# A change to a kernel

A Trainium2 kernel in raw Bass. Each change is traced through the code before it is run; then its result is given, and at the end why.

## The inputs

From the reference program:

~~~python
D_MODEL = 1024
BATCH = 1
SEQ = 1024
DEPTH = 2
DEC_BATCH = 8
DEC_SEQ = 1
PAST_LEN = 1024
PAGE_SIZE = 128
N_EVEN = (DEPTH + 1) // 2
N_ODD = DEPTH // 2
EPS = 1e-6
DN_HEADS = 4
DN_DK = 128
DN_DV = 128
DN_CONV = 4
DN_CHUNK = 64
SW_HEADS = 8
SW_KV_HEADS = 2
SW_GROUP = SW_HEADS // SW_KV_HEADS
SW_HD = 64
WINDOW = 128
GLA_HEADS = 4
GLA_DK = 128
GLA_DV = 256
GLA_RANK = 16
GLA_TAU = 16.0
GLA_CHUNK = 64
D_FF = 4 * D_MODEL
DN_QK = DN_HEADS * DN_DK
DN_V = DN_HEADS * DN_DV
DN_CONV_CH = 2 * DN_QK + DN_V
SW_Q = SW_HEADS * SW_HD
SW_KV = SW_KV_HEADS * SW_HD
EVEN_IN = DN_CONV_CH + DN_V + 2 * DN_HEADS + SW_Q + 2 * SW_KV
EVEN_MIX = DN_V + SW_Q
GLA_QK = GLA_HEADS * GLA_DK
GLA_V = GLA_HEADS * GLA_DV
ODD_IN = 2 * GLA_QK + 2 * GLA_V + GLA_RANK
kernel_name = "hybrid_deltanet_swa_gla_step"
_drawn_inputs = setup_inputs
def setup_inputs(seed: int = 0) -> dict:
    key = jax.random.key(seed)
    ks = iter(jax.random.split(key, 32))
    nrm = lambda shape, s: jax.random.normal(next(ks), shape, jnp.float32) * s
    return {
        "x_prompt": nrm((BATCH, SEQ, D_MODEL), 1.0),
        "x_sample": nrm((DEC_BATCH, DEC_SEQ, D_MODEL), 1.0),
        "state_dn": nrm((N_EVEN, DEC_BATCH, DN_HEADS, DN_DK, DN_DV), 0.1),
        "state_dn_conv": nrm((N_EVEN, DEC_BATCH, DN_CONV - 1, DN_CONV_CH), 1.0),
        "cache_swa_k": nrm((N_EVEN, DEC_BATCH, WINDOW, SW_KV_HEADS, SW_HD), 1.0),
        "cache_swa_v": nrm((N_EVEN, DEC_BATCH, WINDOW, SW_KV_HEADS, SW_HD), 1.0),
        "state_gla": nrm((N_ODD, DEC_BATCH, GLA_HEADS, GLA_DK, GLA_DV), 0.3),
        "norm_mix": 1.0 + nrm((DEPTH, D_MODEL), 0.02),
        "norm_mlp": 1.0 + nrm((DEPTH, D_MODEL), 0.02),
        "norm_final": 1.0 + nrm((D_MODEL,), 0.02),
        "even_w_in": nrm((N_EVEN, D_MODEL, EVEN_IN), D_MODEL ** -0.5),
        "dn_conv_w": nrm((N_EVEN, DN_CONV, DN_CONV_CH), DN_CONV ** -0.5),
        "dn_a_log": jnp.log(jax.random.uniform(next(ks), (N_EVEN, DN_HEADS), jnp.float32, 1.0, 16.0)),
        "dn_dt_bias": nrm((N_EVEN, DN_HEADS), 0.1),
        "dn_norm": 1.0 + nrm((N_EVEN, DN_DV), 0.02),
        "sw_sinks": nrm((N_EVEN, SW_HEADS), 0.5),
        "even_w_out": nrm((N_EVEN, EVEN_MIX, D_MODEL), EVEN_MIX ** -0.5),
        "gla_w_in": nrm((N_ODD, D_MODEL, ODD_IN), D_MODEL ** -0.5),
        "gla_w_gate_up": nrm((N_ODD, GLA_RANK, GLA_QK), GLA_RANK ** -0.5),
        "gla_b_gate": nrm((N_ODD, GLA_QK), 0.1),
        "gla_norm": 1.0 + nrm((N_ODD, GLA_DV), 0.02),
        "gla_w_out": nrm((N_ODD, GLA_V, D_MODEL), GLA_V ** -0.5),
        "mlp_w_up": nrm((DEPTH, D_MODEL, D_FF), D_MODEL ** -0.5),
        "mlp_w_down": nrm((DEPTH, D_FF, D_MODEL), D_FF ** -0.5),
    }
def setup_inputs(seed=0):
    import zlib
    import numpy as np
    out = dict(_drawn_inputs(seed))
    spreads = {}
    factors = {'norm_final': 8.147,
     'dn_norm': 5.963,
     'sw_sinks': 5.642,
     'gla_norm': 26.822,
     'norm_mlp': 2.699}
    for name, (base, spread) in spreads.items():
        noise = np.random.default_rng([zlib.crc32(name.encode()), seed]).standard_normal(out[name].shape)
        drawn = base * np.exp(spread * noise) if base else spread * noise
        out[name] = __import__('jax').numpy.asarray(drawn.astype(out[name].dtype))
    for name, factor in factors.items():
        out[name] = (out[name] * factor).astype(out[name].dtype)
    return out
~~~

## The kernel

This version passes the check below. Parts that the changes do not touch are left out, as marked.

~~~python
import concourse.bass as bass
from concourse import mybir
from contextlib import ExitStack
from dataclasses import dataclass
F32 = mybir.dt.float32
F32R = mybir.dt.float32r
U32 = mybir.dt.uint32
ALU = mybir.AluOpType
ACT = mybir.ActivationFunctionType
AX = mybir.AxisListType
P = 128
D = 1024
# ... lines 13 to 17 left out
HEADS = 4
# ... lines 19 to 30 left out
LEVELS = 7
TOP = LEVELS - 2
# ... lines 33 to 49 left out
class Half:
# ... lines 51 to 56 left out
        self.blocks = range(index * NB // 2, (index + 1) * NB // 2)
# ... lines 58 to 62 left out
    def cols(self, i):
        return slice(i * self.width, (i + 1) * self.width)
FIRST, SECOND = Half(0, 0), Half(1, DEC)
# ... lines 66 to 68 left out
        self.sem, self.names = sem, names.split()
        self.place = {name: i + 1 for i, name in enumerate(self.names)}
        self.given = 0
    def at(self, turn, name):
        return turn * len(self.names) + self.place[name]
# ... lines 74 to 113 left out
    def new_norm(half, vcol, lowers=True):
# ... lines 115 to 149 left out
    def output(half, layer, sums=-1):
# ... lines 151 to 176 left out
    for half, norm in zip(HALVES, firsts):
# ... lines 178 to 195 left out
    c.before = {}
# ... lines 197 to 212 left out
def make(nc, es, ins, outs):
# ... lines 214 to 216 left out
    def at(name, shape, offset, dt=F32):
        return nc.alloc_sbuf_tensor_at(name, shape, dt, offset=offset)
# ... lines 219 to 222 left out
    c.at, c.sem = at, sem
    c.counted = {}
    def marks(name, names):
        if name not in c.counted:
            c.counted[name] = Marks(sem(name), names)
        return c.counted[name]
    c.marks = marks
# ... lines 230 to 245 left out
    c.level_masks, c.causal = take("level_masks", [P, TOP, P]), take("causal", [P, P])
    c.block_masks, c.block_eye = take("block_masks", [P, TOP, BLK]), take("block_eye", [P, BLK])
# ... lines 248 to 255 left out
    for half in HALVES:
# ... lines 257 to 263 left out
    c.ps = es.enter_context(nc.psum_tensor("ps", [P, 8, 512], F32))
# ... lines 265 to 293 left out
    bank = 2 * ((tile.g if g is None else g) % 2)
    half = tile.half
# ... lines 296 to 301 left out
def weave(c, dense, mixers):
    turn = {"phase": 0, "step": 0}
    at, owed = -1, 0
    def step():
        phase, own = mixers[turn["phase"]]
        next(own, None)
        pace = phase.paces[turn["step"]]
        turn["step"] += 1
        if turn["step"] == len(phase.paces):
# ... lines 311 to 329 left out
    at = c.slot_at["b"](0)
# ... lines 331 to 338 left out
def setup_sync(c, sp):
# ... lines 340 to 342 left out
    for k in range(KT):
        cols = slice(k * P, (k + 1) * P)
        sp.dma_start(c.rows[:, 0:NB // 2, cols], prompt[:, 0:NB // 2, cols]).then_inc(c.prompt_in[k], 16)
# ... lines 346 to 376 left out
def masks_gpsimd(c, pool):
# ... lines 378 to 389 left out
    for level in range(1, TOP):
# ... lines 391 to 412 left out
        last = c.nc.tensor.transpose(c.ps[:, 4 + k % 4, b * P:(b + 1) * P], c.rows[:, b, k * P:(k + 1) * P], c.ident[:])
# ... lines 414 to 448 left out
    last = len(c.keeps) - 1
# ... lines 450 to 453 left out
def split_lower(c, eng, ops, tile):
# ... lines 455 to 458 left out
    ops.tensor_tensor(c.w_lo[:, slot], c.w_raw[:, slot], c.w_hi[:, slot].bitcast(F32), ALU.subtract
# ... lines 460 to 503 left out
def dense_tensor(c, pe):
    t = c.nc.tensor
    prev = None
    for item in c.plan:
# ... lines 508 to 514 left out
        half, g = item.half, item.g
        from_x = item.kind in ("conv", "proj", "up")
        hi, lo = (c.act_hi, c.act_lo) if from_x else (c.op_hi[half.name], c.op_lo[half.name])
        bank, slot = 2 * (g % 2), g % 2
        for k in range(KT):
# ... lines 520 to 538 left out
            for n, (w, x) in enumerate(((c.w_hi, hi), (c.w_hi, lo), (c.w_lo, hi))):
                for i in range(half.pieces):
                    last = t.matmul(c.ps[:, bank + i, 0:half.width], w[:, slot, k, :], x[:, k, half.cols(i)],
# ... lines 542 to 553 left out
def sum_squares(c, pe, norm, g):
    half = c.norm_half[norm]
    pe.wait_ge(c.evac_done, g)
    pe.wait_ge(c.added, KT * (norm + 1))
    for i in range(half.pieces):
        last = c.nc.tensor.matmul(c.ps[:, 2 * ((g + 1) % 2) + i, 0:half.width], c.ones[:], sums_buffer(c, norm)[:, half.cols(i)],
# ... lines 560 to 562 left out
    half = c.norm_half[norm]
    bank = 2 * ((g + 1) % 2)
# ... lines 565 to 572 left out
    half = c.norm_half[norm]
# ... lines 574 to 649 left out
def dense_gpsimd(c, pool):
    g = c.nc.gpsimd
    prev = None
    def add_square(norm, k):
# ... lines 654 to 660 left out
        else:
            pool.wait_ge(c.added, KT * norm + k)
            g.tensor_tensor(sums_buffer(c, norm)[:, 0:n], sums_buffer(c, norm)[:, 0:n], sq, ALU.add).then_inc(c.added, 1)
# ... lines 664 to 679 left out
def dense_vector(c, dve):
    v = c.nc.vector
    prev = None
    def lower(norm, k, x):
# ... lines 684 to 686 left out
        v.scalar_tensor_tensor(out=c.act_lo[:, k, 0:n], in0=x, scalar=c.vcols[:, w:w + 1],
                               in1=c.act_hi[:, k, 0:n].bitcast(F32), op0=ALU.mult, op1=ALU.subtract
                               ).then_inc(c.lower, 1)
    for item in c.plan:
# ... lines 691 to 702 left out
        for k in range(KT):
# ... lines 704 to 717 left out
            if k == 3 and prev and prev.kind == "up":
                dve.wait_ge(c.hid_upper, prev.hidden + 1)
                v.tensor_tensor(c.op_lo[prev.half.name][:, prev.t, :], c.h[:, prev.t % 2, 0:prev.half.n],
                                c.op_hi[prev.half.name][:, prev.t, :].bitcast(F32), ALU.subtract
# ... lines 722 to 726 left out
def take_product(c, dve, tile):
    v = c.nc.vector
    half, n = tile.half, tile.half.n
# ... lines 730 to 733 left out
    if tile.kind in ("out", "down"):
# ... lines 735 to 739 left out
        v.tensor_tensor(x, x, product, ALU.add).then_inc(c.evac_done, 1)
# ... lines 741 to 773 left out
def conv_vector(c, dve, tile, part):
    v = c.nc.vector
    half, t = tile.half, tile.t
# ... lines 777 to 793 left out
    v.scalar_tensor_tensor(out=o[:, 0:m0], in0=u[:, i:i + m0], scalar=w(i), in1=o[:, 0:m0], op0=ALU.mult, op1=ALU.add
                           ).then_inc(c.conved, 1)
    if half is SECOND:
        past = c.buf_cols[:, t, :].rearrange("p (b i) -> p i b", i=HALO)[:, i, :]
        v.scalar_tensor_tensor(out=o[:, m0:], in0=past, scalar=w(i), in1=o[:, m0:], op0=ALU.mult, op1=ALU.add
# ... lines 799 to 811 left out
class SecondRows(Phase):
    opens = "rows_b"
    def __init__(self, c):
        self.c, self.need = c, 1
        self.T = c.marks("late_turned", "x0 x1 x2 x3 x4 x5 x6 x7 s b")
        self.S = c.marks("late_placed", "x0 x1 x2 x3 x4 x5 x6 x7 s b")
        self.paces = [3] * 10
    def tensor(self, pe):
        c, t, S = self.c, self.c.nc.tensor, self.S
# ... lines 821 to 866 left out
        self.marks, self.turn = marks, turn
    def __call__(self, name):
        return self.marks.done(self.turn, name)
    def at(self, name):
        return self.marks.sem, self.marks.at(self.turn, name)
class DeltaGates(Phase):
    def __init__(self, c, half, area, need):
        self.c, self.half, self.need = c, half, need
        n = half.n
        self.y, self.t1, self.mask = area("gate_in", [8, n]), area("gate_tmp", [8, n]), area("chunk_mask", [8, n])
        self.sq, self.r = area("unit_squares", [P, HEADS, n]), area("unit_factor", [P, n])
        turn = half.index
        self.T = Turn(c.marks("unit_by_tensor", "sum0 " + " ".join(f"wide{i}" for i in range(HEADS)) + " sum1 "
                              + " ".join(f"wide{i + HEADS}" for i in range(HEADS))), turn)
# ... lines 881 to 887 stand in the diff
    def over(self, eng):
        eng.wait_ge(*self.T.at("wide7"))
        eng.wait_ge(*self.S.at("e1"))
        eng.wait_ge(*self.V.at("u7"))
    def sync(self, sp):
        rows = self.c.proj[self.half.name][:, T_AB, :]
        for _ in range(4):
# ... lines 895 to 900 left out
        c, g, half = self.c, self.c.nc.gpsimd, self.half
# ... lines 902 to 918 left out
    def tensor(self, pe):
        c, t, half = self.c, self.c.nc.tensor, self.half
# ... lines 921 to 924 left out
        for group in range(2):
# ... lines 926 to 930 left out
            for n in range(half.pieces):
                for h, blk in enumerate(BLOCKS):
                    last = t.matmul(c.ps[blk, 4 + n, 0:half.width], c.ones[:, blk], self.sq[:, h, half.cols(n)],
# ... lines 934 to 938 left out
            for turn in range(half.pieces):
# ... lines 940 to 943 left out
                for n in range(half.pieces):
                    for i in members:
                        blk = BLOCKS[i % HEADS]
                        one = c.ident[blk, blk.start:blk.start + 1].to_broadcast([P // 4, P])
                        last = t.matmul(c.ps[:, self.bank(i) + n, 0:half.width], one, self.r[blk, half.cols(n)], start=True,
# ... lines 949 to 958 left out
        c, half, bank = self.c, self.half, self.bank(i)
        return c.ps[:, bank, 0:half.width] if half.pieces == 1 else c.ps[:, bank:bank + 2, 0:half.width]
    def scalar(self, act):
        c, a, half = self.c, self.c.nc.scalar.activation, self.half
# ... lines 963 to 987 left out
    def vector(self, dve):
        c, v, half = self.c, self.c.nc.vector, self.half
# ... lines 990 to 999 left out
        v.tensor_scalar(y[:], rows[0:8], gs[:, 0:1], gs[:, 1:2], ALU.mult, ALU.add).then_inc(*self.V("y"))
# ... lines 1001 to 1006 left out
        v.scalar_tensor_tensor(out=y[:], in0=y[:], scalar=0.0, in1=t1[:], op0=ALU.max, op1=ALU.add
# ... lines 1008 to 1012 left out
        v.tensor_tensor_scan(rows[0:8], self.mask[:], y[:], 0.0, ALU.mult, ALU.add).then_inc(*self.V("sum"))
# ... lines 1014 to 1029 left out
def per_head(cols):
    return cols.unsqueeze(2).to_broadcast([P, HEADS, P])
# ... lines 1032 to 1044 left out
class Delta(Phase):
    def __init__(self, c, half, area):
        self.c, self.half, self.need = c, half, 0
# ... lines 1048 to 1050 left out
        (self.dec, self.qeg, self.mt, self.kdc, self.vb, self.past, self.vnw, self.tt, self.att) = (buf(n) for n in names)
        self.bb = self.past
        self.ms = area("level_parts", [P, TOP - 1, HEADS, BLK])
        self.md, self.xs = area("m_blocks", [P, HEADS, BLK]), area("x", [P, HEADS, BLK])
        self.tb = area("inv_blocks", [P, 2, HEADS, BLK])
        self.x_top, self.tn = area("x_top", [P, HEADS, RUN]), area("inv_first", [P, HEADS, RUN])
        self.cols, self.ecols = area("cols", [P, 2 * HEADS]), area("exp_cols", [P, 2 * HEADS])
        self.rest = area("chunk_rest", [P, HEADS])
        self.beg, self.el = area("beta_decay", [P, HEADS]), area("chunk_decay", [P, HEADS])
        levels = range(1, LEVELS)
        self.T = c.marks("delta_by_tensor", "cols g beta kk qk kn vn " + " ".join(f"x{n} y{n}" for n in levels)
# ... lines 1062 to 1069 stand in the diff
        else:
            block = [6, 8, 4] + [4, 2] * (LEVELS - 1) + [2, 2, 4]
        self.paces = block * len(half.blocks)
    def over(self, eng):
        b = self.half.blocks[-1]
        eng.wait_ge(self.T.sem, self.T.end(b))
        eng.wait_ge(self.S.sem, self.S.end(b))
        eng.wait_ge(self.V.sem, self.V.end(b))
    def gpsimd(self, pool):
        c, g, half = self.c, self.c.nc.gpsimd, self.half
# ... lines 1080 to 1085 left out
    def tensor(self, pe):
        c, t, half = self.c, self.c.nc.tensor, self.half
        S, V = self.S, self.V
        proj = c.proj[half.name]
        A, B, C, E = (heads(c.ps[:, n, :]) for n in range(4, 8))
# ... lines 1091 to 1093 left out
        def products(out, left, right):
            for h in range(HEADS):
                last = t.matmul(out[:, h], left[:, h], right[:, h], start=True, stop=True)
            return last
        for b in half.blocks:
            tok, did = half.tokens(b), Turn(self.T, b)
            q, k, x = (proj[:, s:s + HEADS, tok] for s in (T_Q, T_K, T_V))
            if b != half.blocks[0]:
                pe.wait_ge(V.sem, V.at(b - 1, "s"))
                pe.wait_ge(S.sem, S.at(b - 1, "o"))
            t.transpose(c.ps[:, 4, 2 * P:2 * P + 2 * HEADS], rows[0:2 * HEADS, tok], c.ident[0:2 * HEADS, 0:2 * HEADS]
                        ).then_inc(*did("cols"))
# ... lines 1106 to 1113 left out
            pe.wait_ge(S.sem, S.at(b, "bb"))
            pe.wait_ge(V.sem, V.at(b, "rest"))
            products(A, k, k).then_inc(*did("kk"))
# ... lines 1117 to 1130 left out
            products(A, k, self.state).then_inc(*did("ks"))
            yield
            pe.wait_ge(V.sem, V.at(b, "left"))
            products(B, self.tt, self.vb).then_inc(*did("v"))
            yield
            pe.wait_ge(S.sem, S.at(b, "v"))
            pe.wait_ge(V.sem, V.at(b, "qeg"))
            for h in range(HEADS):
                t.matmul(C[:, h], self.state[:, h], self.qeg[:, h], start=True, stop=False)
                last = t.matmul(C[:, h], self.vnw[:, h], self.att[:, h], start=False, stop=True)
            last.then_inc(*did("o"))
            products(E, self.kdc, self.vnw).then_inc(*did("d"))
# ... lines 1143 to 1146 left out
    def level(self, pe, b, level, did):
        c, t, V = self.c, self.c.nc.tensor, self.V
        X = self.banks(c, level)[0]
        by_block = X[:, 0:HEADS * BLK].rearrange("p (h n) -> p h n", h=HEADS)
        if level == 1:
            pe.wait_ge(V.sem, V.at(b, "parts"))
        elif level <= TOP:
            pe.wait_ge(V.sem, V.at(b, f"inv{level - 1}"))
        else:
            pe.wait_ge(V.sem, V.at(b, "first1"))
        for h in range(HEADS):
            if level < TOP:
                for blk in BLOCKS:
                    last = t.matmul(by_block[blk, h], self.ms[blk, level - 1, h], self.tb[blk, 0, h], start=True, stop=True)
            elif level == TOP:
                for early, late in runs(level):
                    last = t.matmul(by_block[late, h], self.mt[early, h, late], self.tb[early, 0, h], start=True, stop=True)
            else:
                early, late = runs(level)[0]
                last = t.matmul(X[late, h * RUN:(h + 1) * RUN], self.mt[early, h, late], self.tn[early, h], start=True,
                                stop=True)
        last.then_inc(*did(f"x{level}"))
    def growth(self, pe, b, level, did):
# ... lines 1170 to 1173 left out
        if level == 1:
            pe.wait_ge(self.V.sem, self.V.at(b, "att"))
        if level == LEVELS - 1:
            pe.wait_ge(self.V.sem, self.V.at(b, "t5"))
            pe.wait_ge(self.S.sem, self.S.at(b, "diagonal"))
        for h in range(HEADS):
            if level < TOP:
# ... lines 1181 to 1184 left out
            elif level == TOP:
# ... lines 1186 to 1193 left out
        last.then_inc(*did(f"y{level}"))
    def scalar(self, act):
        c, a, half = self.c, self.c.nc.scalar.activation, self.half
        T, V = self.T, self.V
        A, B, C, E = (heads(c.ps[:, n, :]) for n in range(4, 8))
        c.delta_gates[half.name].over(act)
        for b in half.blocks:
            tok, did = half.tokens(b), Turn(self.S, b)
            act.wait_ge(T.sem, T.at(b, "beta"))
            cols = c.ps[:, 4, 2 * P:2 * P + 2 * HEADS]
            a(self.cols[:], cols, ACT.Copy).then_inc(*did("cols"))
            a(self.ecols[:], cols, ACT.Exp).then_inc(*did("ecols"))
            a(self.qeg[:], c.ps[:, 4:8, 0:P], ACT.Exp).then_inc(*did("egb"))
            a(self.bb[:], c.ps[:, 4:8, P:2 * P], ACT.Exp).then_inc(*did("bb"))
            act.wait_ge(V.sem, V.at(b, "diff"))
            a(self.dec[:], self.dec[:], ACT.Exp).then_inc(*did("dec"))
            act.wait_ge(V.sem, V.at(b, "rest"))
            a(self.rest[:], self.rest[:], ACT.Exp).then_inc(*did("rest"))
            yield
            yield
            yield
            for level in range(1, LEVELS):
                X = self.banks(c, level)[0]
                act.wait_ge(T.sem, T.at(b, f"x{level}"))
                if level < TOP:
                    last = a(self.xs[:], X[:, 0:HEADS * BLK].rearrange("p (h n) -> p h n", h=HEADS), ACT.Copy)
                elif level == TOP:
# ... lines 1221 to 1226 left out
                if level == TOP:
# ... lines 1228 to 1240 left out
    def vector(self, dve):
        c, v, half = self.c, self.c.nc.vector, self.half
        T, S = self.T, self.S
        A, B, C, E = (heads(c.ps[:, n, :]) for n in range(4, 8))
# ... lines 1245 to 1249 left out
            dve.wait_ge(c.masks_made, c.masks_all)
            for blk in BLOCKS:
                v.tensor_copy(c.block_masks[blk], c.level_masks[blk, :, blk])
                last = v.tensor_copy(c.block_eye[blk], c.ident[blk, blk])
            last.then_inc(c.delta_zeroed, 1)
            dve.wait_ge(c.delta_zeroed, 2)
        dve.wait_ge(self.cleared, 2)
# ... lines 1257 to 1272 stand in the diff
                                   op1=ALU.mult).then_inc(*did("decb"))
            dve.wait_ge(T.sem, T.at(b, "kk"))
            dve.wait_ge(at.sem, at.at(b, "decb"))
            v.tensor_tensor(self.mt[:], A, self.bb[:], ALU.mult).then_inc(*did("mt"))
            dve.wait_ge(at.sem, at.at(b, "mt"))
            for blk in BLOCKS:
                last = v.tensor_copy(self.md[blk], self.mt[blk, :, blk])
            last.then_inc(*did("blocks"))
            dve.wait_ge(at.sem, at.at(b, "blocks"))
            v.tensor_tensor(self.xs[:], self.md[:], c.block_masks[:, 0].unsqueeze(1).to_broadcast(flat), ALU.mult
                            ).then_inc(*did("part0"))
            dve.wait_ge(at.sem, at.at(b, "part0"))
            v.tensor_tensor(self.tb[:, 1], self.xs[:], c.block_eye[:].unsqueeze(1).to_broadcast(flat), ALU.add
                            ).then_inc(*did("t0"))
            dve.wait_ge(at.sem, at.at(b, "t0"))
            v.transpose(self.tb[:, 0].rearrange("p h n -> p (h n)"), self.tb[:, 1].rearrange("p h n -> p (h n)")
                        ).then_inc(*did("n0"))
            shape = [P, TOP - 1, HEADS, BLK]
            v.tensor_tensor(self.ms[:], self.md[:].unsqueeze(1).to_broadcast(shape),
                            c.block_masks[:, 1:TOP].unsqueeze(2).to_broadcast(shape), ALU.mult).then_inc(*did("parts"))
            yield
            dve.wait_ge(T.sem, T.at(b, "qk"))
            v.tensor_tensor(self.att[:], B, self.dec[:], ALU.mult).then_inc(*did("att"))
            dve.wait_ge(T.sem, T.at(b, "kn"))
            dve.wait_ge(S.sem, S.at(b, "rest"))
            v.tensor_tensor(self.kdc[:], C, per_head(self.rest[:]), ALU.mult).then_inc(*did("kdc"))
            yield
            for level in range(1, LEVELS):
                Y = self.banks(c, level)[1]
                by_block = Y[:, 0:2 * HEADS * BLK].rearrange("p (a h n) -> p a h n", a=2, h=HEADS)
                if level == 1:
                    dve.wait_ge(T.sem, T.at(b, "vn"))
                    v.tensor_tensor(self.vb[:], E, per_head(self.ecols[:, HEADS:2 * HEADS]), ALU.mult).then_inc(*did("vb"))
                if level == 3:
                    v.tensor_tensor(self.qeg[:], proj[:, T_Q:T_Q + HEADS, half.tokens(b)], self.qeg[:], ALU.mult
                                    ).then_inc(*did("qeg"))
                yield
                if level == TOP:
                    dve.wait_ge(at.sem, at.at(b, f"inv{level - 1}"))
                    for blk in BLOCKS[0:2]:
                        last = v.tensor_copy(self.tn[blk, :, blk], self.tb[blk, 0])
                    last.then_inc(*did("first0"))
                dve.wait_ge(T.sem, T.at(b, f"y{level}"))
                if level < TOP:
                    dve.wait_ge(at.sem, at.at(b, f"inv{level - 1}" if level > 1 else "n0"))
                    v.tensor_tensor(self.tb[:], self.tb[:], by_block, ALU.add).then_inc(*did(f"inv{level}"))
                elif level == TOP:
                    first, second = BLOCKS[0:2]
                    v.tensor_copy(self.tn[second, :, first], by_block[second, 0]).then_inc(*did("first1"))
                    for early, late in runs(level):
                        last = v.tensor_copy(self.tt[early, :, late], by_block[early, 1])
                    last.then_inc(*did("t5"))
                else:
                    early, late = runs(level)[0]
                    v.tensor_copy(self.tt[early, :, late], Y[early, 0:HEADS * RUN].rearrange("p (h n) -> p h n", h=HEADS)
                                  ).then_inc(*did("t6"))
# ... lines 1329 to 1337 stand in the diff
            if b:
                dve.wait_ge(at.sem, at.at(b - 1, "s"))
            for h in range(HEADS):
                last = v.scalar_tensor_tensor(out=self.state[:, h], in0=self.state[:, h], scalar=self.el[:, h:h + 1],
                                              in1=E[:, h], op0=ALU.mult, op1=ALU.add)
            last.then_inc(*did("s"))
            yield
    def sync(self, sp):
        c = self.c
        if self.half is SECOND:
            for _ in range(len(self.paces) - 1):
# ... lines 1349 to 1353 left out
class DeltaSamples(Phase):
    def __init__(self, c, area):
# ... lines 1356 to 1359 left out
        self.both = area("products", [P, DEC, HEADS, 2])
# ... lines 1361 to 1366 left out
        self.T = Turn(c.marks("ds_by_tensor", "gates dots t0 t1 t2 mult turned rows " + " ".join(f"wide{b}" for b in bs)), 0)
        self.S = Turn(c.marks("ds_by_scalar", "gates t0 t1 t2 gathered rows " + " ".join(f"decay{b}" for b in bs)), 0)
        self.V = Turn(c.marks("ds_by_vector", "zero prod own dots both e v vnew eq dv o "
                              + " ".join(f"new{b}" for b in bs)), 0)
        self.loaded, self.stored, self.tail_stored = c.sem("ds_loaded"), c.sem("ds_stored"), c.sem("ds_tail_stored")
        self.paces = [4] * (5 + DEC)
# ... lines 1373 to 1401 left out
        past = slice(SECOND.prompt, SECOND.n)
# ... lines 1403 to 1468 left out
    def vector(self, dve):
        c, v = self.c, self.c.nc.vector
        proj = c.proj["b"]
        past = slice(SECOND.prompt, SECOND.n)
# ... lines 1473 to 1475 left out
        did = self.V
# ... lines 1477 to 1493 left out
        v.tensor_copy(by_head, turned.rearrange("p h (n b) -> p n h b", n=2)).then_inc(*did("both"))
# ... lines 1495 to 1498 left out
        v.tensor_tensor(self.vnew, x, self.tmp[:], ALU.subtract).then_inc(*did("v"))
# ... lines 1500 to 1505 left out
        v.tensor_tensor(q, self.tmp[:], self.prod[:], ALU.add).then_inc(*did("o"))
        yield
        yield
        for b in range(DEC):
            dve.wait_ge(*self.T.at(f"wide{b}"))
            dve.wait_ge(*self.S.at(f"decay{b}"))
            for h in range(HEADS):
                u = b * HEADS + h
                last = v.scalar_tensor_tensor(out=self.states[:, u], in0=self.wide(b, h),
                                              scalar=k[:, h, b:b + 1], in1=self.states[:, u], op0=ALU.mult, op1=ALU.add)
# ... lines 1516 to 1518 left out
class Window(Phase):
    def __init__(self, c, half, area, need):
        self.c, self.half, self.need = c, half, need
# ... lines 1522 to 1531 left out
        self.S = c.marks("window_by_scalar", "exp0 exp1 es")
        self.S2 = c.marks("window_taken_by_scalar", "p0 p1 p2 p3 o")
        self.V = c.marks("window_by_vector", "b0 b2 b1 b3 max mx nm es vn sums rd sc0 sc1")
        self.G = c.marks("window_by_gpsimd", "rel late early")
        n = len(half.blocks)
        if half is FIRST:
            self.paces = [1, 2, 3, 1, 3, 1, 1, 2, 1] * n + [1, 3, 1, 1]
        else:
            self.paces = [2, 4, 5, 2, 5, 3, 3, 4, 3] * n + [2, 5, 2, 2] + [2, 2]
    def turns(self):
        return [(b, b - 1 if b != self.half.blocks[0] else None) for b in self.half.blocks]
    def over(self, eng):
        b = self.half.blocks[-1]
# ... lines 1545 to 1560 left out
        did = Turn(self.G, turn)
# ... lines 1562 to 1575 left out
    def parts(b):
        return (1,) if b == 0 else (0, 1)
    def tensor(self, pe):
        c, t, half = self.c, self.c.nc.tensor, self.half
        T, T2, S, S2, V = self.T, self.T2, self.S, self.S2, self.V
# ... lines 1581 to 1583 left out
        def turn(b, n):
            pe.wait_ge(V.sem, V.at(b, f"sc{n}"))
            for h in range(4 * n, 4 * n + 4):
                for a in self.parts(b):
# ... lines 1588 to 1591 left out
        def values(b):
# ... lines 1593 to 1595 left out
            for h in range(SWH):
                rows, kv = slice(HD * (h % 2), HD * (h % 2) + HD), h // 4
                for a in self.parts(b):
                    last = t.matmul(c.ps[rows, 4, (h // 2) * P:(h // 2 + 1) * P],
                                    self.vn[:, slot if a else 1 - slot, kv * HD:(kv + 1) * HD], self.pt[h // 4][:, h % 4, a],
                                    start=a == self.parts(b)[0], stop=a == 1)
            last.then_inc(*T2.done(b, "o"))
        for b, past in self.turns():
# ... lines 1604 to 1606 left out
            if past is not None:
                pe.wait_ge(V.sem, V.at(past, "vn"))
                if past - 1 in half.blocks:
                    pe.wait_ge(S2.sem, S2.at(past - 1, "o"))
            for pair in range(0, SWH, 2):
                for a in self.parts(b):
# ... lines 1613 to 1634 left out
        last = half.blocks[-1]
# ... lines 1636 to 1647 left out
    def scalar(self, act):
        c, a, half = self.c, self.c.nc.scalar.activation, self.half
        T, T2, V = self.T, self.T2, self.V
# ... lines 1651 to 1670 left out
        keys(half.blocks[0])
        for b, past in self.turns():
# ... lines 1673 to 1681 left out
            if b != half.blocks[-1]:
# ... lines 1683 to 1698 left out
        for n in range(2):
            take(half.blocks[-1], n)
            yield
        yield
        out(half.blocks[-1])
        yield
    def vector(self, dve):
        c, v, half = self.c, self.c.nc.vector, self.half
        T, T2, S = self.T, self.T2, self.S
# ... lines 1708 to 1711 left out
        for b, past in self.turns():
# ... lines 1713 to 1716 left out
            if past is not None and past - 1 in half.blocks:
                dve.wait_ge(T2.sem, T2.at(past - 1, "tr3"))
            for h in (0, 2, 1, 3, 4, 6, 5, 7):
# ... lines 1720 to 1722 left out
                last = v.scalar_tensor_tensor(out=sc[:, h, lo:], in0=self.rel[:, lo:], scalar=-2.0 ** -(h + 1),
                                              in1=c.ps[:, bank, col + lo:col + W2], op0=ALU.mult, op1=ALU.add)
# ... lines 1725 to 1735 left out
            v.tensor_tensor(self.es[:], c.sinks[:], self.mx[:], ALU.subtract).then_inc(*did("es"))
# ... lines 1737 to 1743 left out
            v.tensor_tensor(self.sums[:], self.sums[:], self.es[:], ALU.add).then_inc(*did("sums"))
# ... lines 1745 to 1759 left out
    def sync(self, sp):
        c, V = self.c, self.V
        if self.half is SECOND:
            for _ in range(len(self.paces) - 1):
# ... lines 1764 to 1771 left out
class WindowSamples(Phase):
    def __init__(self, c, area):
# ... lines 1774 to 1784 left out
        self.S = Turn(c.marks("ws_by_scalar", "new own k0 k1 exp es pt"), 0)
        self.V = Turn(c.marks("ws_by_vector", "q0 q1 q2 q3 b0 b1 s0 s1 max mx es sub sums add rd sc o0 o1 o2 o3"), 0)
        self.G = Turn(c.marks("ws_by_gpsimd", "rel zero own " + " ".join(f"slope{i}" for i in range(J * G))), 0)
        self.loaded, self.placed, self.stored = c.sem("ws_loaded"), c.sem("ws_placed"), c.sem("ws_stored")
        self.paces = [8, 4, 6, 4, 4, 4, 6, 4, 4, 4]
# ... lines 1790 to 1835 left out
        proj, past = c.proj["b"], slice(SECOND.prompt, SECOND.n)
# ... lines 1837 to 1874 left out
        proj, past = c.proj["b"], slice(SECOND.prompt, SECOND.n)
# ... lines 1876 to 1894 left out
    def vector(self, dve):
        c, v, G, J, U = self.c, self.c.nc.vector, KVH, SWH // KVH, DEC * KVH
        proj, past = c.proj["b"], slice(SECOND.prompt, SECOND.n)
        did, sc, mx, es, sums = self.V, self.sc, self.mx, self.es, self.sums
# ... lines 1899 to 1913 left out
        for grp in range(G):
            v.tensor_tensor(sc[:, grp * DEC:(grp + 1) * DEC, :],
                            c.ps[0:J, 4 + 2 * grp:6 + 2 * grp, :].rearrange("p c (b n) -> p (c b) n", n=P),
                            self.bias[:, grp].unsqueeze(1).to_broadcast([J, DEC, P]), ALU.add).then_inc(*did(f"s{grp}"))
# ... lines 1918 to 1925 left out
        v.tensor_tensor(by_unit(es[:]), self.sk[:].unsqueeze(2).to_broadcast([J, G, DEC]), by_unit(mx[:]), ALU.subtract
                        ).then_inc(*did("es"))
        yield
        v.tensor_tensor(sc[:], sc[:], mx[:].unsqueeze(2).to_broadcast([J, U, P]), ALU.subtract).then_inc(*did("sub"))
# ... lines 1930 to 1932 left out
        v.tensor_reduce(sums[:], sc[:], AX.X, ALU.add).then_inc(*did("sums"))
        dve.wait_ge(*did.at("sums"))
        v.tensor_tensor(sums[:], sums[:], es[:], ALU.add).then_inc(*did("add"))
        dve.wait_ge(*did.at("add"))
# ... lines 1937 to 1949 left out
class Finish(Phase):
    def __init__(self, c, half, layer, area):
        self.c, self.half, self.layer, self.need = c, half, layer, 0
        self.opens = ("even_", "odd_")[layer] + half.name
        self.parts = layer + 1
        n = half.n
        self.sq, self.r = area("squares", [P, HEADS, self.parts, n]), area("factor", [P, n])
        self.o = [self.sq[:, i] for i in range(2)]
        self.plain = [] if layer else list(range(T_SQ, T_SQ + HEADS))
        sem = lambda name: c.sem(f"finish_{name}")
# ... lines 1960 to 1968 left out
        self.paces = [3] * 7 if turn == 0 else [8, 8, 6, 6, 6, 6, 6]
# ... lines 1970 to 1986 left out
    def gpsimd(self, pool):
        c, g, parts = self.c, self.c.nc.gpsimd, self.parts
        self.before(pool)
        for h in range(HEADS):
            for j in range(parts):
                o = c.proj[self.half.name][:, h * parts + j, :]
# ... lines 1993 to 1995 left out
    def tensor(self, pe):
        c, t, half, parts = self.c, self.c.nc.tensor, self.half, self.parts
# ... lines 1998 to 2000 left out
        pe.wait_ge(self.squares, self.gates0 + HEADS * parts)
        for i in range(half.pieces):
            for j in range(parts):
# ... lines 2004 to 2011 left out
        for h0 in range(0, HEADS, at_once):
            if h0:
                yield
                pe.wait_ge(self.normed, self.gates0 + h0 * parts)
# ... lines 2016 to 2024 left out
    def scalar(self, act):
        c, a, half, parts = self.c, self.c.nc.scalar.activation, self.half, self.parts
# ... lines 2027 to 2030 left out
        def uppers(h):
            for j in range(parts):
                act.wait_ge(self.normed, self.gates0 + h * parts + j + 1)
# ... lines 2034 to 2042 left out
        a(half.folded(self.r[:]), sums, ACT.Ln, bias=c.eps[:], scale=1.0 / (parts * P)).then_inc(self.logged, 1)
# ... lines 2044 to 2050 left out
    def vector(self, dve):
        c, v, half, parts = self.c, self.c.nc.vector, self.half, self.parts
# ... lines 2053 to 2056 left out
        def lower(t, nth, src):
            dve.wait_ge(self.uppered, self.tiles0 + nth)
            v.tensor_tensor(lo[:, t, :], src, hi[:, t, :].bitcast(F32), ALU.subtract).then_inc(self.lowered, 1)
# ... lines 2060 to 2066 left out
        def norm(h):
            dve.wait_ge(self.spread, self.heads0 + h + 1)
            factor = c.ps[:, self.bank(h):self.bank(h) + half.pieces, 0:half.width]
            for j in range(parts):
                t = h * parts + j
                dve.wait_ge(self.gated, self.gates0 + t + 1)
                if h >= 2:
                    dve.wait_ge(self.lowered, self.tiles0 + (HEADS if self.plain else 0) + (h - 2) * parts + j + 1)
# ... lines 2075 to 2101 left out
        self.c, self.half, self.need, self.logs = c, half, need, logs
# ... lines 2103 to 2109 left out
        self.S = Turn(c.marks("gg_by_scalar", "exp0 exp1 log0 log1"), turn)
        self.V = Turn(c.marks("gg_by_vector", "y0 y1 low0 y2 y3 low1 min0 sum0 sum1 min1 sum2 sum3"), turn)
        self.G = Turn(c.marks("gg_by_gpsimd", "mask0 mask1"), turn)
        self.loaded, self.copied = c.sem("gg_loaded"), c.sem("gg_rows_copied")
        self.paces = [9, 4, 4, 6, 3, 3]
# ... lines 2115 to 2144 left out
        c, half = self.c, self.half
# ... lines 2146 to 2182 left out
        c, v, half = self.c, self.c.nc.vector, self.half
        did = self.V
# ... lines 2185 to 2214 left out
class Gla(Phase):
    def __init__(self, c, half, logs, area):
        self.c, self.half, self.need, self.logs = c, half, c.first["proj", 1, half.name] + 17, logs
        self.state = c.gla_state
        buf = lambda name, n=HEADS: area(name, [P, n, P])
        self.eg, self.qeg, self.kd, self.kdn, self.att = (buf(n) for n in "decay q_decayed k_left k_rows attention".split())
# ... lines 2221 to 2226 left out
        self.S = c.marks("gla_by_scalar", "eg vn0 vn1 " + " ".join(f"e{n}" for n in range(LEVELS + 1)) + " kdn o0 o1")
        self.V = c.marks("gla_by_vector", "diag qeg e0 l0 " + " ".join(f"e{n} l{n} sel{n - 1}" for n in lv[1:])
                         + f" blocks kd sel{LEVELS - 1} s")
        self.G = c.marks("gla_by_gpsimd", " ".join(f"e{n} l{n}" for n in lv) + " left")
        self.paces = [6] * (11 * len(half.blocks) - 1) + [6 if half is FIRST else 10]
# ... lines 2232 to 2240 left out
    def gpsimd(self, pool):
        g, half, V = self.c.nc.gpsimd, self.half, self.V
        self.before(pool)
        for b in half.blocks:
            did = Turn(self.G, b)
            lg = self.logs[:, :, half.tokens(b)]
            for level in range(LEVELS):
# ... lines 2248 to 2255 left out
                g.tensor_tensor(to_early, meet, early, ALU.subtract).then_inc(*did(f"e{level}"))
                g.tensor_tensor(to_late, late, meet, ALU.subtract).then_inc(*did(f"l{level}"))
                yield
            pool.wait_ge(V.sem, V.at(b, f"l{LEVELS - 2}"))
            g.tensor_tensor(self.d[LEVELS % 2][:], lg[:, :, P - 1:P].to_broadcast([P, HEADS, P]), lg, ALU.subtract
                            ).then_inc(*did("left"))
            for _ in range(4):
                yield
    def scalar(self, act):
        c, a, half = self.c, self.c.nc.scalar.activation, self.half
        T, V, G = self.T, self.V, self.G
        proj = c.proj[half.name]
        self.before(act)
        for b in half.blocks:
# ... lines 2270 to 2277 left out
            for level in range(LEVELS + 1):
                d = self.d[level % 2]
                act.wait_ge(G.sem, G.at(b, "left" if level == LEVELS else f"l{level}"))
# ... lines 2281 to 2290 left out
        c, t, half = self.c, self.c.nc.tensor, self.half
        S, V = self.S, self.V
# ... lines 2293 to 2349 left out
    def vector(self, dve):
        c, v, half = self.c, self.c.nc.vector, self.half
        T, S = self.T, self.S
# ... lines 2353 to 2356 left out
        v.memset(self.att[:], 0.0).then_inc(self.cleared, 1)
        for b in half.blocks:
# ... lines 2359 to 2364 left out
            v.tensor_tensor(self.qeg[:], q, self.eg[:], ALU.mult).then_inc(*did("qeg"))
# ... lines 2366 to 2395 left out
            last.then_inc(*did("blocks"))
# ... lines 2397 to 2433 left out
        self.S = Turn(c.marks("gs_by_scalar", "eg rows " + " ".join(f"decay{b}" for b in bs) + " gathered"), 0)
        self.V = Turn(c.marks("gs_by_vector", "zero v prod qe own dots dv " + " ".join(f"new{b}" for b in bs) + " o"), 0)
        self.loaded = [c.sem(f"gs_loaded{i}") for i in range(2)]
        self.stored = [c.sem(f"gs_stored{i}") for i in range(2)]
        self.paces = [9] * (4 + DEC)
# ... lines 2439 to 2523 left out
        proj, past, did = c.proj["b"], slice(SECOND.prompt, SECOND.n), self.V
# ... lines 2525 to 2564 left out
        self.c, self.need, self.paces = c, 0, [0]
# ... lines 2566 to 2572 left out
class Final(Phase):
    def __init__(self, c, half, x, area, need):
        self.c, self.half, self.x, self.need = c, half, x, need
# ... lines 2576 to 2578 left out
        self.parts = [(b, P) for b in half.blocks]
        self.T = c.marks("y_by_tensor", "t0 t1")
        self.S = c.marks("y_by_scalar", "r0 r1")
        self.V = c.marks("y_by_vector", "y")
        self.stored = [c.sem(f"y_stored{i}") for i in range(2)]
        self.paces = [6] * (len(self.parts) + 2)
    def over(self, eng):
# ... lines 2586 to 2589 left out
        for stored in self.stored:
            eng.wait_ge(stored, 16 * len(self.parts) // 2)
# ... lines 2592 to 2637 left out
class FinalTail(Phase):
# ... lines 2639 to 2652 left out
    def turn(self, b, t):
        c = self.c
        cols = slice(b * P, (b + 1) * P) if b < self.nb else slice(SECOND.prompt, SECOND.n)
# ... lines 2656 to 2874 left out
~~~

## The check

Each version is built for the chip and then run in the instruction-level simulator with its race detector on. The run must end, and the outputs must be finite and agree with the reference within bounds. A version can fail by a data race, a semaphore race, a deadlock, NaN or inf, wrong values, a read of memory that it has not written, or a refusal by the build. The simulator fills memory that was never written with NaN and refuses most reads of bytes that still belong to an earlier tile.

## Change 1, to the kernel above

~~~diff
--- before.py
+++ after.py
@@ -881,7 +881,7 @@
         self.S = Turn(c.marks("gate_by_scalar", "exp ln l0 e0 l1 e1"), turn)
         self.V = Turn(c.marks("gate_by_vector", "y low soft decay sum " + " ".join(f"u{i}" for i in range(8))), turn)
         self.G = Turn(c.marks("gate_by_gpsimd", "mask0 mask1 " + " ".join(f"s{i}" for i in range(8))), turn)
-        self.paces = [2] * 7 if half is FIRST else [8, 6, 6, 4, 8, 4, 6, 4, 4]
+        self.paces = [2, 2, 3, 3, 2, 4, 2] if half is FIRST else [8, 6, 6, 4, 8, 4, 6, 4, 4]
     @staticmethod
     def slot(i):
         return T_Q + i if i < 4 else T_K + i - 4
@@ -1062,8 +1062,8 @@
                          + " ks v o d")
         self.S = c.marks("delta_by_scalar", "cols ecols egb bb dec rest " + " ".join(f"x{n}" for n in range(1, TOP))
                          + " x5 diagonal x6 v o")
-        self.V = c.marks("delta_by_vector", "beg diff el rest decb mt blocks part0 t0 n0 parts att kdc vb "
-                         + " ".join(f"inv{n}" if n != 3 else "qeg inv3" for n in range(1, TOP)) + " first0 first1 t5 t6 past left s")
+        self.V = c.marks("delta_by_vector", "diff rest beg el decb mt blocks part0 t0 n0 parts att kdc vb "
+                         + " ".join(f"inv{n}" if n != 3 else "qeg inv3" for n in range(1, TOP)) + " first0 first1 t5 t6 left s")
         self.cleared = c.sem(f"delta_{half.name}_cleared")
         if half is FIRST:
             block = [3, 4, 2] + [2, 2] * (LEVELS - 1) + [1, 1, 2]
@@ -1257,16 +1257,17 @@
         flat = [P, HEADS, BLK]
         for b in half.blocks:
             did, at = Turn(self.V, b), self.V
-            dve.wait_ge(S.sem, S.at(b, "ecols"))
-            v.tensor_tensor(self.beg[:], self.ecols[:, 0:HEADS], self.ecols[:, HEADS:2 * HEADS], ALU.mult
-                            ).then_inc(*did("beg"))
-            dve.wait_ge(S.sem, S.at(b, "bb"))
+            dve.wait_ge(S.sem, S.at(b, "cols"))
             for h in range(HEADS):
                 last = v.scalar_tensor_tensor(out=self.dec[:, h], in0=c.ps[:, 4 + h, 0:P], scalar=self.cols[:, h:h + 1],
                                               in1=c.causal[:], op0=ALU.subtract, op1=ALU.add)
             last.then_inc(*did("diff"))
+            v.tensor_tensor(self.rest[:], c.ps[:, 4:8, P - 1], self.cols[:, 0:HEADS], ALU.subtract).then_inc(*did("rest"))
+            dve.wait_ge(S.sem, S.at(b, "ecols"))
+            v.scalar_tensor_tensor(out=self.beg[:], in0=self.ecols[:, 0:HEADS], scalar=-1.0,
+                                   in1=self.ecols[:, HEADS:2 * HEADS], op0=ALU.mult, op1=ALU.mult).then_inc(*did("beg"))
+            dve.wait_ge(S.sem, S.at(b, "egb"))
             v.tensor_copy(self.el[:], self.qeg[:, :, P - 1]).then_inc(*did("el"))
-            v.tensor_tensor(self.rest[:], c.ps[:, 4:8, P - 1], self.cols[:, 0:HEADS], ALU.subtract).then_inc(*did("rest"))
             yield
             dve.wait_ge(S.sem, S.at(b, "dec"))
             v.scalar_tensor_tensor(out=self.bb[:], in0=self.dec[:], scalar=-1.0, in1=self.bb[:], op0=ALU.mult,
@@ -1329,9 +1330,10 @@
                 yield
             dve.wait_ge(T.sem, T.at(b, "ks"))
             dve.wait_ge(at.sem, at.at(b, "vb"))
-            v.tensor_tensor(self.past[:], A, per_head(self.beg[:]), ALU.mult).then_inc(*did("past"))
-            dve.wait_ge(at.sem, at.at(b, "past"))
-            v.tensor_tensor(self.vb[:], self.vb[:], self.past[:], ALU.subtract).then_inc(*did("left"))
+            for h in range(HEADS):
+                last = v.scalar_tensor_tensor(out=self.vb[:, h], in0=A[:, h], scalar=self.beg[:, h:h + 1],
+                                              in1=self.vb[:, h], op0=ALU.mult, op1=ALU.add)
+            last.then_inc(*did("left"))
             yield
             yield
             dve.wait_ge(T.sem, T.at(b, "d"))
~~~

### Trace

1. Diff inventory, in order.
 - `DeltaGates.paces`, FIRST: seven 2s become `[2, 2, 3, 3, 2, 4, 2]`. There are still seven entries; the sum goes from 14 to 18.
 - `delta_by_vector`: `beg diff el rest` becomes `diff rest beg el`, and `past` is dropped. The count per block falls by one.
 - Block start on VectorE: `diff` and `rest` now follow a wait on `cols`. `beg` follows `ecols` and is negated. `el` follows `egb`. The wait on `bb` is gone. Buffers are `dec`, `cols`, `causal`, `rest`, `ecols`, `beg`, `el`, `qeg`; PSUM banks are 4 to 7.
 - Block end: the multiply into `self.past` and the subtraction become four per-head instructions on bank 4 (A), `beg` and `vb`, with one increment, `left`.

2. Paces. Does a phase run out of entries, or finish late enough to block? `weave` takes `phase.paces[turn["step"]]` and moves on when the step equals `len(phase.paces)`, so seven steps still match seven yields. Later mixer steps move relative to the dense work by four units. How the dense plan bounds them is in omitted lines of `weave`, so a deadlock cannot be shown. Nothing printed ties a wait value to the pace sum.

3. Mark arithmetic. `at` returns `turn * len(names) + place`. For block 0, `diff` is 1, `rest` 2, `beg` 3, `el` 4, `decb` 5. Issue order in the new code is diff, rest, beg, el, decb, which matches. At the end the order is `t6`, `left`, `s`, also matching the list. Each name has one increment: the four-head loops increment only through `last`. Blocks 1 to 7 shift by the new length on both the waiting and the incrementing side, because both go through the same `Marks`. No printed line still names `past` as a mark; the local variable `past` in Window is another thing. Some Delta lines are omitted, and a use there cannot be seen.

4. `diff` after `cols` only. Inputs: `c.ps[:, 4 + h, 0:P]`, `self.cols` and `c.causal`. ScalarE issues `cols` after `act.wait_ge(T.sem, T.at(b, "beta"))`, and `beta` is the last of the marks `cols g beta`. TensorE completes matmuls in order, so all four banks are filled. `self.cols` is written by the activation that increments `cols`. The data is complete.

5. Can `diff` overwrite a live `dec`? In block b-1 `dec` is read by `decb` and `att` on VectorE. Block b reaches `cols` only after TensorE passed `V.at(b - 1, "s")`, which is later than both. That wait also closes the previous block's reads of `cols`, `rest`, `beg` and `el`, and `S.at(b - 1, "o")` closes ScalarE's side.

6. Who else is in banks 4 to 7 now? ScalarE after `cols` runs `ecols` on bank 4, then `egb` and `bb` on banks 4 to 7. The removed wait on `bb` kept VectorE's `diff` and `rest` behind these reads. Now VectorE may read bank 4 while `ecols` or `egb` reads it, and similarly banks 5 to 7. Both sides only read PSUM: `egb` writes `qeg`, `bb` writes `self.bb`, `diff` writes `dec`, `rest` writes `self.rest`. The Trainium skill (PSUM page) says that two engines reading one bank and quadrant together raise a collision on the chip and can return wrong data. This is therefore a real silicon hazard. The check here is a simulator with a race detector; no byte is written by either side, so there is no ordinary data race. Whether its bank rule covers two reads is not settled by any printed line. This remains the main risk.

7. Can TensorE overwrite those banks too early? Before `products(A, k, k)` it waits for `S.at(b, "bb")` and `V.at(b, "rest")`. Mark 2 comes after mark 1, and VectorE is FIFO, so `diff` and `rest` have both read their PSUM. `bb` is ScalarE's last read of this input. `beg` and `el`, now after `rest`, touch only SBUF, so the earlier release is safe.

8. ScalarE's waits. `dec` waits for `diff`, and `rest` waits for mark 2, which is the producer of `self.rest`. ScalarE rewrites `rest` after the VectorE write. No cycle: VectorE's `beg` needs `ecols` and `el` needs `egb`, and both are issued by ScalarE before its wait on `diff`.

9. `el` reads `qeg[:, :, P - 1]` after `egb`, its writer. The later in-place `qeg` product on VectorE at level 3 follows waits on `inv1` and `n0`, which lie beyond `el`. Then `decb` reads and writes `bb`: the removed `bb` wait is replaced by `S.at(b, "dec")`, place 5, after `bb` at place 4 on the same FIFO engine. That closes it.

10. The end of the block. Old: vb - A * (e0 * e1). New: `beg` is (e0 * -1) * e1, then A * beg + vb. The values are equal up to rounding. In0 `A[:, h]` is [P, 128] in PSUM, in1 is SBUF, and the scalar `beg[:, h:h + 1]` is [P, 1] fp32: at most one tensor from PSUM, legal. `beg` at mark 3 is covered by the wait on `vb`, as is `vb` itself. The four heads touch disjoint columns, and each updates its own element in place. Bank 4 is filled, per `T.at(b, "ks")`.

11. Does anyone need all four heads? TensorE waits for `left` before `products(B, self.tt, self.vb)`; the increment sits on head 3, and earlier heads complete first on the FIFO queue. `self.past` is the same buffer as `self.bb`; dropping its late write only removes a hazard. The printed reader of `beg` is this loop alone, so the sign change has one consumer in view.

12. Weighing. Counts, signs, operands and reuse of buffers close on printed waits. The riskiest new access is VectorE's read of banks 4 to 7 beside ScalarE's `egb` and `bb` reads. Its data side closes on `act.wait_ge(T.sem, T.at(b, "beta"))` and its release on `pe.wait_ge(V.sem, V.at(b, "rest"))`, but the bank sharing itself has no closing line. Since neither party writes, the forecast is a pass, with a race report on those banks as the chief alternative.

Verdict before the run: it passes the check (chance of passing: 62 in 100).

### Result

The version failed with a data race.

~~~text
PsumBankConflict: PSUM bank conflict (core 0): DVE READ(ps) and the earlier Activation READ(ps) both use PSUM bank 4, partitions 0-31, and nothing orders them: the earlier instruction is Activation instruction #63 and engine DVE is only synchronized with Activation instructions through #60.
Prior Instruction I-2051 : ACT Activation out=[dt.float32@delta_a_past_part_98_set:[[512, 128], [1, 512]]] in=[dt.float32@ps_set+2176:[[4096, 128], [512, 4], [1, 128]], 0, 1, 0] func=ActivationFunctionType.Exp  update:S[delta_by_scalar]++1
Current Instruction I-5239 : DVE TensorScalarPtr wait:S[delta_by_scalar]>=1 out=[dt.float32@delta_a_decay_93_set:[[512, 128], [1, 128]]] in=[dt.float32@ps_set+2048:[[4096, 128], [1, 128]], dt.float32@delta_a_cols_108_set:[[8, 128], [1, 1]], dt.float32@causal_59_set:[[128, 128], [1, 128]]] op0=AluOpType.subtract reverse0=False op1=AluOpType.add reverse1=False apply_transpose=False is_tensor_scalar_addr=False is_scalar_tensor_tensor=True is_tensor_tensor_scan=False negate_second_output=False 
~~~

## Trying a fix

Step 6: VectorE's `diff` read at ps+2048, waiting only `delta_by_scalar` >= 1, is synchronized through Activation #60 (`cols`) and meets #63, the `bb` read at ps+2176, in bank 4. The repair tried here puts `diff` and `rest` behind `bb`, ScalarE's last read of these banks.

~~~diff
--- before.py
+++ after.py
@@ -1258,5 +1258,5 @@
         for b in half.blocks:
             did, at = Turn(self.V, b), self.V
-            dve.wait_ge(S.sem, S.at(b, "cols"))
+            dve.wait_ge(S.sem, S.at(b, "bb"))
             for h in range(HEADS):
                 last = v.scalar_tensor_tensor(out=self.dec[:, h], in0=c.ps[:, 4 + h, 0:P], scalar=self.cols[:, h:h + 1],
~~~

`bb` is place 4, so the wait also covers `cols`, `ecols` and `egb`; `diff` and `rest` then read banks 4 to 7 alone. ScalarE issues `bb` before it waits for `diff`, so no cycle arises, and no mark count changes. TensorE still waits for `bb` and `rest` before refilling the bank. What remains is a fault hidden behind this one, in the altered paces or the four-head `left`; the printed waits cover the latter, so a pass is likely. Chance of passing: 88 in 100.

The patched version passed the check.

The run confirms the repair; it was not run on a chip. The wait on `bb` cures the fault. It gives up `diff` and `rest` starting beside ScalarE's reads and leaves the waits on `ecols` and `egb` redundant; the folded `beg`, four-head `left` and paces stay, unproven singly. "ScalarE's last read of these banks" is too wide: `bb` is the last of the opening reads, and ScalarE reads its level results, `X`, from PSUM later in the block.

## Why change 1 failed

The Trainium skill's PSUM page gives the rule: two engines in one bank and quadrant at once collide, reads against reads included, with status 1004 and mostly wrong data for the readers. The check applies it to accesses that nothing orders. Before the change, `dve.wait_ge(S.sem, S.at(b, "bb"))` protected both VectorE reads. A chip would be harmed where the reads overlap in time.

The trace in hindsight. Step 6 went wrong. It found the exposed reads and cited the collision rule, then set it aside: "no byte is written by either side, so there is no ordinary data race". The check counts an unordered pair of reads by two engines in one PSUM bank and quadrant as a data race. Step 12 repeated the slip with "Since neither party writes, the forecast is a pass", after conceding that "the bank sharing itself has no closing line". Comparing the removed `bb` wait with ScalarE's three unguarded lines after `cols` was enough before the run.

Step 7, on TensorE's release, and step 9, on `el` and `decb`, hold, and the patched version showed no second fault.

To carry over. When a wait between two engines that use PSUM is weakened or removed, list every PSUM bank that each engine reads or writes in the stretch it no longer orders. Two reads of one bank and quadrant on different engines need an ordering just as a write does.
